# A change to a kernel

A Trainium2 kernel in Tile. Each change is traced through the code before it is run; then its result is given, and at the end why.

## The inputs

From the reference program:

~~~python
D_MODEL = 1024
BATCH = 1
SEQ = 1024
DEPTH = 2
BRANCH_W = D_MODEL // 2
N_BRANCHES = 3
POOL_WINDOWS = (2, 4, 8, 16)
POOL_GROUPS = 4
POOL_GROUP_W = BRANCH_W // POOL_GROUPS
RET_HEADS = 4
RET_HEAD_DIM = BRANCH_W // RET_HEADS
RET_CHUNK = 128
ROPE_BASE = 10000.0
RWKV_HEAD_DIM = 64
RWKV_HEADS = BRANCH_W // RWKV_HEAD_DIM
RWKV_W_LORA = 64
RWKV_A_LORA = 64
RWKV_SHIFT_W = 3 * BRANCH_W + RWKV_W_LORA + RWKV_A_LORA
IN_SPLIT_SIZES = (BRANCH_W, BRANCH_W, BRANCH_W, BRANCH_W, BRANCH_W, BRANCH_W,
                  RWKV_SHIFT_W, BRANCH_W, N_BRANCHES * D_MODEL)
D_IN = sum(IN_SPLIT_SIZES)
NORM_EPS = 1e-6
RET_NORM_EPS = 1e-5
RWKV_NORM_EPS = 64e-5
kernel_name = "hybrid_pool_retention_rwkv7_gated_parallel"
_drawn_inputs = setup_inputs
def setup_inputs(seed: int = 0) -> dict:
    key = jax.random.key(seed)
    ks = jax.random.split(key, 24)
    L, D, W = DEPTH, D_MODEL, BRANCH_W
    nrm = jax.random.normal
    f32 = jnp.float32
    return {
        "x": nrm(ks[0], (BATCH, SEQ, D), f32),
        "c": nrm(ks[1], (BATCH, D), f32),
        "positions": jnp.broadcast_to(jnp.arange(SEQ, dtype=jnp.int32), (BATCH, SEQ)),
        "norm_g": 1.0 + 0.05 * nrm(ks[2], (L, D), f32),
        "w_ada": 0.5 * D ** -0.5 * nrm(ks[3], (L, D, 3 * D), f32),
        "b_ada": 0.01 * nrm(ks[4], (L, 3 * D), f32),
        "w_in": D ** -0.5 * nrm(ks[5], (L, D, D_IN), f32),
        "pool_w": POOL_GROUP_W ** -0.5 * nrm(ks[6], (L, POOL_GROUPS, POOL_GROUP_W, POOL_GROUP_W), f32),
        "pool_scale": 1.0 + 0.1 * nrm(ks[7], (L, W), f32),
        "ret_norm_g": 1.0 + 0.05 * nrm(ks[8], (L, W), f32),
        "rwkv_shift_mu": jax.random.uniform(ks[9], (L, RWKV_SHIFT_W), f32),
        "rwkv_w0": jax.random.uniform(ks[10], (L, W), f32, -6.0, 1.0),
        "rwkv_w2": 0.5 * RWKV_W_LORA ** -0.5 * nrm(ks[11], (L, RWKV_W_LORA, W), f32),
        "rwkv_a0": 0.1 * nrm(ks[12], (L, W), f32),
        "rwkv_a2": 0.5 * RWKV_A_LORA ** -0.5 * nrm(ks[13], (L, RWKV_A_LORA, W), f32),
        "rwkv_k_k": 0.85 + 0.05 * nrm(ks[14], (L, W), f32),
        "rwkv_k_a": 1.0 + 0.05 * nrm(ks[15], (L, W), f32),
        "rwkv_r_k": 0.1 * nrm(ks[16], (L, RWKV_HEADS, RWKV_HEAD_DIM), f32),
        "rwkv_ln_w": 1.0 + 0.05 * nrm(ks[17], (L, W), f32),
        "rwkv_ln_b": 0.01 * nrm(ks[18], (L, W), f32),
        "w_branch": W ** -0.5 * nrm(ks[19], (L, N_BRANCHES, W, D), f32),
        "w_out": D ** -0.5 * nrm(ks[20], (L, D, D), f32),
        "final_g": 1.0 + 0.05 * nrm(ks[21], (D,), f32),
    }
def setup_inputs(seed=0):
    import zlib
    import numpy as np
    out = dict(_drawn_inputs(seed))
    spreads = {}
    factors = {'b_ada': 4.673,
     'pool_scale': 3.8,
     'ret_norm_g': 7.291,
     'rwkv_w2': 7.6,
     'rwkv_a0': 8.0,
     'rwkv_k_k': 4.199,
     'rwkv_k_a': 4.306,
     'rwkv_ln_w': 6.786,
     'rwkv_ln_b': 46.861}
    for name, (base, spread) in spreads.items():
        noise = np.random.default_rng([zlib.crc32(name.encode()), seed]).standard_normal(out[name].shape)
        drawn = base * np.exp(spread * noise) if base else spread * noise
        out[name] = __import__('jax').numpy.asarray(drawn.astype(out[name].dtype))
    for name, factor in factors.items():
        out[name] = (out[name] * factor).astype(out[name].dtype)
    return out
~~~

## The kernel

This version passes the check below. Parts that the changes do not touch are left out, as marked.

~~~python
import math
from collections import deque
from contextlib import ExitStack
import concourse.bass as bass
import concourse.tile as tile
from concourse import mybir
from concourse._compat import with_exitstack
F32 = mybir.dt.float32
F32R = mybir.dt.float32r
I32 = mybir.dt.int32
AF = mybir.ActivationFunctionType
ALU = mybir.AluOpType
PSUM = bass.MemoryType.PSUM
DRAM = bass.MemoryType.DRAM
P = 128
D = 1024
T = 1024
L = 2
W = 512
HF = 512
NKT = D // P
# ... lines 22 to 47 left out
def RW(h):
    return [("k", h), ("r", h), ("v", h)]
def RT(h):
    return [("rq", h), ("rk", h), ("rv", h), ("rg", h)]
def PL(g):
    return [("pu", g), ("pg", g)]
def GT(n, *ds):
    return [("gate", n, d) for d in ds]
def BR(n, *ds):
    return [("br", n, d) for d in ds]
ITEMS = [("lora",)]
for _i in range(4):
    ITEMS += RW(_i) + PL(_i) + RT(_i) + [("wg", _i)]
for _i in range(3):
    ITEMS += GT(_i, *range(8)) + BR(_i, 0, 2, 4, 6)
ITEMS += [("out", d) for d in range(8)]
ADA = []
_n = 0
SHIFT, SCALE = {}, {}
for _c, _k in ((0, 1), (1, 1), (2, 1), (3, 1), (4, 2), (6, 2)):
    _o = sum(len(a[1]) for a in ADA)
    for _i in range(_k):
        SCALE[_c + _i], SHIFT[_c + _i] = _o + _i, _o + _k + _i
    ADA.append((_c, [8 + _c + _i for _i in range(_k)] + [_c + _i for _i in range(_k)], _n))
    _n += 4 * _k
for _c in (16, 20):
# ... lines 74 to 79 stand in the diff
    cp = ctx.enter_context(tc.tile_pool(name="cp", bufs=1))
    hp_ = ctx.enter_context(tc.tile_pool(name="hb", bufs=32))
    wp = ctx.enter_context(tc.tile_pool(name="wp", bufs=2))
    gp = ctx.enter_context(tc.tile_pool(name="gp", bufs=1))
    rp = ctx.enter_context(tc.tile_pool(name="rp", bufs=4))
    tp = ctx.enter_context(tc.tile_pool(name="tp", bufs=4))
    sp = ctx.enter_context(tc.tile_pool(name="sp", bufs=2))
    ps_a = ctx.enter_context(tc.tile_pool(name="psa", bufs=3, space=PSUM))
    ps_m = ctx.enter_context(tc.tile_pool(name="psm", bufs=2, space=PSUM))
    ps_c = ctx.enter_context(tc.tile_pool(name="psc", bufs=1, space=PSUM))
    dp = ctx.enter_context(tc.tile_pool(name="dp", bufs=1, space=DRAM))
    uid = [0]
    def gtile(s):
        return gp.tile([P, 32 * P + 8], F32, tag="G", name=nm(s))
    pin = tc.keep_in_program_order
    def nm(s):
        uid[0] += 1
        return f"{s}_{uid[0]}"
    def slot(tag, n, w=HF):
        def f(s, dt=F32):
            return tp.tile([P, w], dt, tag=tag, name=nm(s), bufs=n)
        return f
    t_rk = slot("rk", 4)
    t_lt = slot("lt", 4)
    t_ri = slot("ri", 14)
    t_mi = slot("mi", 8, HF + 16)
    t_mo = slot("mo", 4, HF + 16)
    t_vp = slot("vp", 2)
    t_cs = slot("cs", 3)
    mi = lambda s: t_mi(s)[:, 0:HF]
    mo = lambda s: t_mo(s)[:, 0:HF]
    def mx(s):
        t = ps_m.tile([P, HF], F32, tag="mx", name=nm(s))
        if len(mxq) == 2:
            behind[t.name] = mxq.popleft()
        mxq.append(t.name)
# ... lines 116 to 121 left out
    def hb(s):
        return hp_.tile([P, HF], F32R, tag="hb", name=nm(s))
    def r8(s):
        return rp.tile([P, 2048], F32, tag="r8", name=nm(s))
# ... lines 126 to 135 left out
    for l in range(L):
        v = cp.tile([P, NVEC], F32, name=f"vec{l}")
        vec.append(v)
# ... lines 139 to 145 left out
    mod = [cp.tile([P, 24], F32, name=f"mod{l}") for l in range(L)]
    acoef = [cp.tile([P, 8], F32, name=f"acoef{l}") for l in range(L)]
    omu = [cp.tile([P, 13], F32, name=f"omu{l}") for l in range(L)]
    oka = [cp.tile([P, 4], F32, name=f"oka{l}") for l in range(L)]
# ... lines 150 to 168 left out
    def cond_act():
        cth = sp.tile([P, 8], F32, tag="mn", name=nm("cth"))
# ... lines 171 to 174 left out
    def ada_load(l, g, slot_, ws, n):
        for _ in range(n):
            w = slot_("wada")
            nc.sync.dma_start(out=w, in_=w_ada[l, ADA[g][2] + len(ws)])
            ws.append(w)
    def ada(l, g, slot_, gap=2200, acc_=t_lt, ws=None):
# ... lines 181 to 183 left out
        late = ws is None
        ws = [] if late else ws
        part = acc if late else mx("ada_ps")[:, 0:W_]
        for kt in range(NKT):
            i, o = divmod(kt * W_, HF)
            if late and o == 0:
                ada_load(l, g, slot_, ws, min(i + 2, 2 * n) - len(ws))
            w = ws[i][:, o : o + W_]
            if kt == 0:
                nc.vector.tensor_scalar_mul(part, w, cact[:, 0:1])
            else:
                nc.vector.scalar_tensor_tensor(
                    part if kt < NKT - 1 else acc, w, cact[:, kt : kt + 1], part, op0=ALU.mult, op1=ALU.add
                )
            yield gap
        if late:
            yield wait(acc)
        ps = mx("adaps")
        for m in range(n):
            mmul(ps[:, m : m + 1], acc[:, m * P : (m + 1) * P], ones)
        ada_end(l, g, ps)
        yield
    def ada_end(l, g, ps):
        c, cols, _ = ADA[g]
# ... lines 208 to 219 left out
    def run(gen):
        for _ in gen:
            pass
    rope_d = dp.tile([3, P, HF], F32, name="rope_d")
    def rope_tables():
        yield 15000
        MAGIC = 12582912.0
        TWO_PI = 2.0 * math.pi
        cw, left = [], TWO_PI
        for _ in range(3):
            e = 2.0 ** (math.frexp(left)[1] - 8)
            cw.append(math.floor(left / e) * e)
            left -= cw[-1]
        cw.append(left)
# ... lines 234 to 252 stand in the diff
            for a in (n, ang):
                nc.vector.tensor_scalar(a, a, PI_F, -PI_F, op0=ALU.min, op1=ALU.max)
            nc.scalar.activation(n[0:64, :], n[0:64, :], AF.Sin)
            nc.scalar.activation(n[64:128, :], ang[64:128, :], AF.Sin)
            for r in range(2):
                nc.sync.dma_start(out=rope_d[h, 64 * r : 64 * r + 64, :], in_=n[0:64, :])
            nc.sync.dma_start(out=rope_d[2, 64 * h : 64 * h + 64, :], in_=n[64:128, :])
# ... lines 260 to 265 stand in the diff
    due = {k: 0.0 for k in names}
    clock = [0.0]
    ET = mybir.EngineType
    idle_at = {ET.DVE: 0.0, ET.Activation: 0.0, ET.Pool: 0.0}
    ready = {}
    mxq = deque()
    behind = {}
    seen = [None]
    def cost(i, e, ins, outs):
        n = max(x.free_size() for x in ins + outs)
        if e == ET.Activation:
            return 215 + 0.75 * n + 90 * (len(ins) - 1)
        if e == ET.Pool:
            return 1100 if n <= 16 and len(ins) > 1 else 260 + 2.1 * n
# ... lines 280 to 286 left out
    def settle():
        if seen[0] is None:
            return
        insts = nc.cur_bb.bb.instructions
        for j in range(seen[0], len(insts)):
            i = insts[j]
            e = i.engine
            if e not in idle_at and e != ET.PE and e != ET.SP:
                continue
            ins, outs = (
                [b for b in (getattr(x, "bass_ap", None) for x in y) if b is not None] for y in (i.ins, i.outs)
            )
            if not outs:
                continue
            t = max([ready.get(x.tensor.name, 0.0) for x in ins] + [0.0])
            base = t if any(x.space == PSUM for x in ins) else clock[0]
            if e == ET.PE:
                t = clock[0] + 280
            elif e != ET.SP:
                c = cost(i, e, ins, outs)
                idle_at[e] = max(idle_at[e], base) + c
                t = max(t + c, idle_at[e]) + 80
                for x in ins:
                    if x.space == PSUM:
                        ready[x.tensor.name] = max(ready.get(x.tensor.name, 0.0), t)
            for x in outs:
                ready[x.tensor.name] = t
        seen[0] = len(insts)
    def await_(out, *ins):
        names = [x.tensor.name for x in ins] + [behind.pop(out.tensor.name, "")]
        clock[0] = max(clock[0], *(ready.get(n, 0.0) for n in names))
    def advance(k):
        q = lanes[k]
        if not q:
            return False
        settle()
        try:
            dt = next(q[0])
        except StopIteration:
            q.popleft()
            dt = 0.0
        due[k] = max(due[k], clock[0]) + (dt or 0.0)
        return True
    def wait(*aps, spare=0.0):
        settle()
        names = [x.tensor.name if hasattr(x, "tensor") else x.name for x in aps]
        t = max(ready.get(n, 0.0) for n in names) + spare
        if len(mxq) == 2:
            t = max(t, ready.get(mxq[0], 0.0) + 600)
        return max(0.0, t - clock[0])
    def pace(limit=900.0):
        settle()
        return max(0.0, idle_at[ET.DVE] - clock[0] - limit)
    def at(*aps):
        return clock[0] + wait(*aps)
    def until(t):
        return max(0.0, t - clock[0])
    def side(*gens):
        q = [[clock[0], g] for g in gens]
        while q:
            e = min(q, key=lambda e: e[0])
            if e[0] > clock[0]:
                yield e[0] - clock[0]
                continue
            settle()
            try:
                dt = next(e[1])
            except StopIteration:
                q.remove(e)
                continue
            e[0] = max(e[0], clock[0]) + (dt or 0.0)
    def pump():
        for k in names:
            while lanes[k] and due[k] <= clock[0] and advance(k):
                pass
    def drain(*ks):
        while any(lanes[k] for k in ks):
            for k in ks:
                if lanes[k]:
                    clock[0] = max(clock[0], due[k])
                    advance(k)
    def finish(k, task):
        while task in lanes[k]:
            clock[0] = max(clock[0], due[k])
            advance(k)
    def add(k, task):
        if not lanes[k]:
            due[k] = clock[0]
        lanes[k].append(task)
        return task
    def mmul(out, lhsT, rhs, start=True, stop=True, timed=False, **kw):
        n = rhs.free_size()
        fast = rhs.dtype == F32R
        settle()
        await_(out, *(() if timed else (lhsT, rhs)))
        m = lhsT.free_size()
        clock[0] += (n + 32) / 2.4 if fast else 2 * max(n, 1.6 * m - 92, m - 16) * 0.875
        return nc.tensor.matmul(out, lhsT=lhsT, rhs=rhs, start=start, stop=stop, **kw)
    def trans(out, in_, timed=False):
        settle()
        await_(out, *(() if timed else (in_,)))
        clock[0] += 109.0
        nc.tensor.transpose(out, in_, ident)
    prog = {}
    early = [set() for _ in range(L)]
    halves = [0] * L
    posts = {}
    gleft = [24] * L
    def kept(l):
        return l + 1 == L
    def out_order(l, part):
        return (2, 3, 0, 4, 5, 1, 6, 7) if kept(l) and part else range(8)
    keep_w = {}
    def plan():
        for l in range(L):
            yield from ((l, it) for it in plan_layer(l))
# ... lines 403 to 410 stand in the diff
                done += 1
                if done < 4:
                    yield from RW(done)
# ... lines 414 to 449 stand in the diff
        if it[0] == "out" and it[1] >= 2 and kept(l):
            if it[2]:
                wready.append((it, keep_w[it[1]]))
                return
            if it[1] < 6:
                t = r8("wout")
            else:
                if it[1] == 6:
                    keep_w["G"] = gtile("wG")
                t = keep_w["G"][:, 2048 * (it[1] - 6) : 2048 * (it[1] - 5)]
        elif big:
            t = r8("wbig")
        parts = []
        for j in range(2):
            if t is not None:
                o = j * D
                hi, lo = t[:, o : o + HF].bitcast(F32R), t[:, o + HF : o + D].bitcast(F32R)
            else:
                hi = wp.tile([P, HF], F32R, tag="wh", name=nm("wh"), bufs=3)
                lo = wp.tile([P, HF], F32R, tag="wl", name=nm("wl"), bufs=3)
            raw = wp.tile([P, HF], F32, tag="wr", name=nm("wr"), bufs=3)
            nc.sync.dma_start(out=raw, in_=w_all[l, ITEMS.index(it[:2] if it[0] == "out" else it), j])
            split(raw, hi, lo)
            parts.append((hi, lo))
        if it[0] == "out":
            keep_w[it[1]] = parts
        wready.append((it, parts))
    def mm1(ps, w, k, r, start, stop):
        (whi, wlo), (rh, rl) = w, r
        for j, (a, b) in enumerate(((whi, rh), (whi, rl), (wlo, rh))):
            mmul(ps, a[:, k * P : (k + 1) * P], b, start=(start and j == 0), stop=(stop and j == 2))
            pump()
# ... lines 482 to 484 left out
    def acc_ps():
        return ps_a.tile([P, HF], F32, tag="acc", name=nm("acc"))
    def split(src, hi, lo, eng=nc.gpsimd):
        nc.scalar.copy(hi, src)
        eng.tensor_tensor(lo, src, hi.bitcast(F32), op=ALU.subtract)
    def sq_acc(acc, x, first, eng=nc.vector):
        if first:
# ... lines 492 to 499 left out
    def rstd_task(accs, res, late=True):
        n = accs[0].free_size() // P
        ps = mx("ssps")
        for i, acc in enumerate(accs):
            for j in range(n):
                mmul(
# ... lines 506 to 508 left out
        rn = sp.tile([P, 4], F32, tag="rn", name=nm("rn"))[:, 0:n]
        if late:
            nc.scalar.activation(rn, ps[:, 0:n], AF.Sqrt, bias=eps_n, scale=1.0 / D)
            nc.vector.reciprocal(rn, rn)
        else:
            nc.vector.tensor_scalar(rn, ps[:, 0:n], 1.0 / D, NORM_EPS, op0=ALU.mult, op1=ALU.add)
            nc.gpsimd.tensor_tensor(rn, rn, mhalf.to_broadcast([P, n]), op=ALU.pow)
        yield 1200
        if seen[0] is not None:
            yield wait(rn)
        bc = mx("rbc")[:, 0 : n * P]
        for j in range(n):
            mmul(bc[:, j * P : (j + 1) * P], rn[:, j : j + 1].to_broadcast([P, P]), ident)
        res.append(bc)
    def norm_task(l, xs, acc, res, wait, late):
        yield wait
        box = []
        yield from rstd_task(acc, box, False)
        for kt in range(NKT):
# ... lines 528 to 533 stand in the diff
        box = []
        yield from rstd_task(acc, box)
        if h:
            rb = t_lt("rbs")[:, sl]
            nc.scalar.copy(rb, box[0])
        n = sl.stop - sl.start
        m = HF // n
        for d in range(8):
            if d % m == 0:
                o = mo("fin")
            y = o[:, d % m * n : d % m * n + n]
            if h and d in (5, 7):
                nc.gpsimd.tensor_tensor(y, xs[d][:, sl], rb, op=ALU.mult)
            else:
                nc.vector.tensor_tensor(y, xs[d][:, sl], box[0], op=ALU.mult)
# ... lines 549 to 554 left out
    def affine_hi(l, kt, x, res, eng=None):
        nc.scalar.activation(
            x, x, AF.Identity, bias=mod[l][:, SHIFT[kt] : SHIFT[kt] + 1], scale=acoef[l][:, kt : kt + 1]
        )
        hi, lo = hb("hhi"), hb("hlo")
        if eng is nc.vector:
            nc.vector.tensor_copy(hi, x)
        else:
            nc.scalar.copy(hi, x)
        res.append((hi, lo))
    def affine_lo(x, r, eng):
        eng.tensor_tensor(r[1], x, r[0].bitcast(F32), op=ALU.subtract)
    def pool_task(l, g, u, sg):
        pw = [sp.tile([P, P], F32R, tag=f"pw{j}", name=nm("pw"), bufs=1) for j in range(2)]
        raw = mo("pwraw")[:, 0:P]
        nc.sync.dma_start(out=raw, in_=pool_w[l, g])
        split(raw, *pw)
        w = WINDOWS[g]
        XW = HF + 16
        for h in range(2):
            ux = u[h]
            cur, step = ux, 1
            while step < w:
                nxt = t_mo("pt")
                lo = 2 * step - 1
                nc.gpsimd.tensor_tensor(
                    nxt[:, lo:XW], cur[:, lo:XW], cur[:, lo - step : XW - step], op=ALU.add
                )
                cur = nxt
# ... lines 584 to 586 left out
            pin(nc.vector.scalar_tensor_tensor(
                d, cur[:, 16:XW], 1.0 / w, ux[:, 16:XW], op0=ALU.mult, op1=ALU.subtract
            ))
            if h == 0:
                o = CST["cnt"] + 16 * g
                nc.vector.tensor_tensor(d[:, 0:w], cur[:, 16 : 16 + w], cst[:, o : o + w], op=ALU.mult)
                nc.vector.tensor_tensor(d[:, 0:w], d[:, 0:w], ux[:, 16 : 16 + w], op=ALU.subtract)
            yield 2400
            dh, dl = t_mo("pdh", F32R)[:, 0:HF], t_mo("pdl", F32R)[:, 0:HF]
            split(d, dh, dl, nc.vector)
            yield 600
            yield wait(dh, dl, spare=2500)
            ps = mx("pps")
            for j, (a, b) in enumerate(((pw[0], dh), (pw[0], dl), (pw[1], dh))):
                mmul(ps, a, b, start=(j == 0), stop=(j == 2))
# ... lines 602 to 608 left out
    def layer_norm(y, n, w, eps, tile_, eng=nc.vector):
        y3 = y.rearrange("p (n w) -> p n w", w=w)
        mean = sp.tile([P, n], F32, tag="mn", name=nm("mn"))
        nc.vector.tensor_reduce(mean, y3, axis=mybir.AxisListType.X, op=ALU.add)
        nc.vector.tensor_scalar_mul(mean, mean, 1.0 / w)
        yc = tile_("yc")
        yc3 = yc.rearrange("p (n w) -> p n w", w=w)
        eng.tensor_tensor(
            yc3, y3, mean.unsqueeze(2).to_broadcast([P, n, w]), op=ALU.subtract
        )
        sq = tile_("ysq")
# ... lines 620 to 627 left out
    def ret_task(l, hd, qT, kT, vT, sg):
# ... lines 629 to 634 left out
        for h in range(2):
            cl = lambda t, c: t[:, c * P : (c + 1) * P]
            yield wait(kT[h], qT[h])
# ... lines 638 to 643 left out
            yield wait(kT[h])
# ... lines 645 to 647 left out
            kt = mo("rkt")
            nc.scalar.activation(kt, ps, AF.Copy, scale=tl)
            yield 900
            yield wait(vT[h])
# ... lines 652 to 657 left out
            yield wait(kt, vt, spare=1000)
# ... lines 659 to 671 left out
            yield wait(sm, vt, *(x for x in R if x is not None), spare=1500)
# ... lines 673 to 682 left out
            yield wait(yn, spare=3000)
# ... lines 684 to 696 left out
    def rwkv_task(l, hp, kT, rT, vp, lt, lw):
# ... lines 698 to 705 left out
        Z = r8("Z").rearrange("p (c n) -> p c n", n=P)
# ... lines 707 to 712 left out
        def prepare(h):
            cr = slice(8 * h, 8 * h + 8)
            yield wait(*lt[h])
            pss = [mx("lw"), cyt()]
            lora_mm(pss, lw, hc, lt[h])
            sg = t_ri("sg")
            nc.scalar.activation(sg, pss[0], AF.Tanh, bias=vv(l, "w0", hp), scale=0.5)
            yield 400
            aT = t_ri("aT")
            nc.scalar.activation(aT, pss[1], AF.Tanh, bias=vv(l, "a0", hp), scale=0.5)
            sq = t_ri("ksq")
            nc.scalar.activation(sq, kT[h], AF.Square, scale=vv(l, "k_k", hp))
            sqh = t_ri("ksh", F32R)
            nc.scalar.copy(sqh, sq)
            sql = t_ri("ksl", F32R)
            nc.vector.tensor_tensor(sql, sq, sqh.bitcast(F32), op=ALU.subtract)
            Lc = t_ri("Lc")
            for c in range(8):
                if c % 2 == 0:
                    yield pace()
                cc = slice(c * CH, (c + 1) * CH)
                nc.vector.tensor_tensor_scan(Lc[:, cc], one64, sg[:, cc], 0.0, op0=ALU.add, op1=ALU.add)
            yield wait(sqh, sql, spare=1000)
            nps = mx("nps")
            mmul(nps, bone, sqh, start=True, stop=False)
            mmul(nps, bone, sql, start=False, stop=True)
# ... lines 739 to 743 left out
            yield wait(Lc)
# ... lines 745 to 771 left out
            whole[h] = max(at(AR), at(BK))
# ... lines 773 to 775 left out
            rkh = t_ri("rkh", F32R)
            nc.scalar.copy(rkh, rk)
            rkl = t_ri("rkl", F32R)
            nc.gpsimd.tensor_tensor(rkl, rk, rkh.bitcast(F32), op=ALU.subtract)
            yield wait(vp[h])
            ps = mx("vt")
            for c in range(4):
                trans(ps[:, c * P : (c + 1) * P], vp[h][:, c * P : (c + 1) * P])
            for par in range(2):
                nc.scalar.copy(
                    Z[64:128, 8 * h + par : 8 * h + 8 : 2, :],
                    ps[64 * par : 64 * par + 64, :].rearrange("p (c n) -> p c n", n=P),
                )
            rks.append((rkh, rkl))
        def bonus(h):
            yield wait(*rks[h], spare=500)
            ps = mx("bon")
            mmul(ps, bone, rks[h][0], start=True, stop=False)
            mmul(ps, bone, rks[h][1], start=False, stop=True)
            bv = t_ri("bv")
            nc.vector.scalar_tensor_tensor(bv, ps, 0.5, vp[h], op0=ALU.mult, op1=ALU.mult)
# ... lines 797 to 803 stand in the diff
                for c in range(4):
                    trans(ps[:, c * P : (c + 1) * P], jt(BK, slice(0, P), c0 + c), timed=True)
                nc.scalar.copy(BKt[:, c0 : c0 + 4, :], ps.rearrange("p (c n) -> p c n", n=P))
                yield 1300
            for q in range(2):
                c0 = 8 * h + 4 * q
                gps = [mx("g"), cyt()]
                for j in range(4):
                    for hd in range(2):
                        rows = slice(64 * hd, 64 * hd + 64)
                        mmul(gps[hd][:, j * P : (j + 1) * P], jt(BK, rows, c0 + j), jt(AR, rows, c0 + j), timed=True)
                for hd in range(2):
                    u0 = 16 * hd + c0
                    nc.vector.tensor_tensor(
                        G[:, u0 : u0 + 4, :], gps[hd].rearrange("p (u n) -> p u n", n=P), rm, op=ALU.mult
                    )
                yield 2600
            yield from bonus(h)
        yield from prepare(0)
        yield from side(scores(0), prepare(1))
        yield from scores(1)
        prog[(l, hp)] = 0
        MT = r8("MT")
# ... lines 827 to 830 left out
        def back(b):
            q = slice(32 * b, 32 * b + 32)
# ... lines 833 to 835 left out
        def invert():
            for b in range(2):
                q = slice(32 * b, 32 * b + 32)
# ... lines 839 to 843 left out
                nc.scalar.copy(M[q, :], Lo[q, :])
            yield wait(two)
            M3, L3 = (x.rearrange("p (t s) -> p t s", s=32) for x in (M, Lo))
            tm = t_ri("tm")[0:64, :]
# ... lines 848 to 863 left out
        def states():
            for q in range(4):
                yield wait(G, Z)
                ps = mx("av")
                for j in range(8):
                    c, hd = 4 * q + j // 2, j % 2
                    mmul(
                        ps[0:64, j * 64 : j * 64 + 64],
                        G[64:128, 16 * hd + c, 64:128],
                        Z[64:128, c, 64 * hd : 64 * hd + 64],
                    )
                nc.scalar.copy(AV[:, q * HF : (q + 1) * HF], ps[0:64, :])
                yield 1500
        yield from side(states(), invert())
        yield pace()
        back(1)
        whole[1] = at(G)
        yield until(start[0] + 400)
        left = []
        for q in range(2):
            ps = mx("m1")
            for u in range(16):
                uu = 16 * q + u
                mmul(ps[32:64, u * 32 : u * 32 + 32], G[0:32, uu, 96:128], T13[:, uu, :], timed=True)
            nc.scalar.copy(T1[32:64, q * HF : (q + 1) * HF], ps[32:64, :])
            left.append(max(whole[1], at(MT)) + 300)
# ... lines 890 to 903 left out
        yield wait(G)
        SS = [sp.tile([P, P], F32, tag="S", name=nm("S"), bufs=2) for _ in range(2)]
        for S in SS:
            nc.gpsimd.memset(S, 0.0)
        yield wait(MT, *SS)
        yout = []
        for c in range(16):
# ... lines 911 to 930 left out
            yield wait(xst)
# ... lines 932 to 937 left out
            yield wait(Z)
# ... lines 939 to 946 left out
            for hd in range(2):
                cols = slice(64 * hd, 64 * hd + 64)
                mmul(
# ... lines 950 to 953 left out
                    skip_group_check=True,
# ... lines 955 to 957 left out
            yield wait(Sn)
# ... lines 959 to 962 left out
    def rwkv_post(l, hp, h, yn, bv):
        yield 6500
        yield wait(yn, spare=3000)
        ps = mx("yt")
# ... lines 967 to 988 left out
    def rotary(ps, h, dst):
# ... lines 990 to 994 left out
        lo, hi = ps[0:64, :], ps[64:128, :]
        t = mo("rot")
        nc.vector.tensor_tensor(dst, ps, rope[h], op=ALU.mult)
# ... lines 998 to 1007 left out
        raw = wp.tile([P, W], F32, tag="wr", name=nm("lraw"), bufs=3)
# ... lines 1009 to 1013 left out
        nc.scalar.activation(s, ps, AF.Tanh, scale=0.5)
        nc.vector.scalar_tensor_tensor(s, s, 1.0, ps, op0=ALU.add, op1=ALU.mult)
    def evac(item, ps, h):
# ... lines 1017 to 1025 left out
        elif kind in ("k", "r", "v"):
# ... lines 1027 to 1061 left out
        elif kind in ("pg", "rg"):
# ... lines 1063 to 1071 left out
        elif kind in ("rq", "rk"):
# ... lines 1073 to 1088 left out
    xin = [[], []]
# ... lines 1090 to 1093 left out
        for kt in kts:
# ... lines 1095 to 1099 left out
        for kt in kts:
# ... lines 1101 to 1127 left out
        for kt in kts:
# ... lines 1129 to 1133 left out
    def affine(h, kt):
        x = xin[h][kt]
        b, a = mod[0][:, SHIFT[kt] : SHIFT[kt] + 1], acoef[0][:, kt : kt + 1]
        hi, lo = hb("hhi"), hb("hlo")
        nc.scalar.activation(hi, x, AF.Identity, bias=b, scale=a)
        nc.scalar.activation(x, x, AF.Identity, bias=b, scale=a)
        h_cur[h].append((hi, lo))
    def low(eng, h, kt):
        hi, lo = h_cur[h][kt]
        eng.tensor_tensor(lo, xin[h][kt], hi.bitcast(F32), op=ALU.subtract)
    wraw = {}
    def wdma(j, *tiles):
        for i in tiles:
            if j == 0:
                wbig.append(r8("wbig"))
            wraw[j, i] = wp.tile([P, HF], F32, tag="wr", name=nm("wr"), bufs=3)
            nc.sync.dma_start(out=wraw[j, i], in_=w_all[0, i, j])
    def wsp(j, *tiles):
        for i in tiles:
            o = j * D
            hi, lo = wbig[i][:, o : o + HF].bitcast(F32R), wbig[i][:, o + HF : o + D].bitcast(F32R)
# ... lines 1155 to 1164 left out
        for _ in range(n):
            next(g)
    with tc.manual_schedule(engines={ET.PE, ET.DVE, ET.Activation, ET.Pool}):
# ... lines 1168 to 1172 left out
        def both(kt, eng=None):
# ... lines 1174 to 1176 left out
        def astep(g, nxt=None):
# ... lines 1178 to 1190 left out
        for g, n in ((2, 4), (3, 2)):
            for _ in range(n):
                w = wp.tile([P, HF], F32, tag=("wh", "wl")[_ % 2], name=nm("wada"), bufs=3)
                ada_load(0, g, lambda _: w, aw[g], 1)
# ... lines 1195 to 1226 left out
        acc6[0] = [acc_ps() for _ in range(3)]
        mms(0, 0)
        normed(1, 2, 3)
        acc6[1] = [ps_c.tile([P, HF], F32, tag="ch", name=nm("acc")), cyt(), cyt()]
# ... lines 1231 to 1263 left out
        astep(5)
        mms(0, 4)
        mms(1, 4)
        normed(1, 6, 7, eng=V)
        mms(0, 5)
        mms(1, 5, 0, 1)
        steps(gs[5], 1)
        mms(1, 5, 2)
        both(6, V)
        both(7, V)
        wprep(True)
        wprep()
        mms(0, 6)
        mms(0, 7)
# ... lines 1278 to 1283 stand in the diff
        evac(FIRST[i], acc6[0][i], 0)
    for i in range(3):
        evac(FIRST[i], acc6[1][i], 1)
    wprep()
    setup_rest()
    add("mix", rope_tables())
    late_ada = [(0, g) for g in (6, 7)] + [(1, g) for g in range(8)]
    for l in range(L):
        if l:
            enter_layer(l)
        hs = h_cur
        def in_tile(ws, h):
            ps = acc_ps()
            for j in range(2):
                mm3(ps, ws[j], hs[h][4 * j : 4 * j + 4], j == 0, j == 1)
            return ps
        def in_tile2(ws):
            pss = [acc_ps(), acc_ps()]
            for j in range(2):
                for h in range(2):
                    mm3(pss[h], ws[j], hs[h][4 * j : 4 * j + 4], j == 0, j == 1)
            return pss
        if l:
            first = [wready.popleft() for _ in range(3)]
            assert [it for it, _ in first] == FIRST
            for h in range(2):
                finish("norm", ntask[h])
                for it, ws in first:
                    if h == 1 and it == first[0][0]:
                        wprep()
# ... lines 1314 to 1319 stand in the diff
        wready.popleft()
        drain("rwkv", "mix")
        gate_ada = []
        add("ada", iter([6000]))
        while late_ada:
# ... lines 1325 to 1330 stand in the diff
            if (n, h) in ((0, 0), (1, 1)):
                return [t_ri("oz") for _ in range(8)]
            if (n, h) in ((0, 1), (2, 0)):
                return [mi("oy") for _ in range(8)]
            G = gtile("oG")
            return [G[:, i * HF : (i + 1) * HF] for i in range(8)]
        def load_o(n, h):
            at_ = slots_o(n, h)
            for kt in range(4):
                o = mo("ol")
                nc.sync.dma_start(out=o, in_=od[l][n, kt, h])
                hi, lo = (x.bitcast(F32R) for x in at_[2 * kt : 2 * kt + 2])
                split(o, hi, lo)
                osplit[n][h].append((hi, lo))
                yield 1250
        gs_free = [t_ri] * 6 + [t_rk] * 4 + [t_vp] * 2 + [t_cs] * 2
        gs_used = {}
        def gate_tile(key):
            gs_used[key] = gs_free.pop(0)
            gates[key] = gs_used[key]("gs")
            return gates[key]
        brs = deque((n, d) for n in range(3) for d in (0, 2, 4, 6))
        def prefetch():
# ... lines 1354 to 1360 stand in the diff
                            nc.sync.dma_start(out=gate_tile((n, d, h)), in_=gd[n, d, h])
        osplit = [[[], []] for _ in range(3)]
        unsplit = deque()
        otask = {}
        def next_o(n, h):
            if n < 3:
                otask[n, h] = add("norm", load_o(n, h))
        for nh in ((0, 0), (0, 1), (1, 0)):
            next_o(*nh)
        mt = [r8("mrg") for _ in range(4)]
        merged = [[None, None] for _ in range(8)]
        while wready[0][0][0] != "out":
            it, ws = wready.popleft()
            prefetch()
            wprep()
            if it[0] == "wg":
                for h, ps in enumerate(in_tile2(ws)):
                    evac(it, ps, h)
            elif it[0] == "gate":
                n, d = it[1], it[2]
                gleft[l] -= 1
                for h, ps in enumerate(in_tile2(ws)):
                    nc.scalar.activation(gate_tile((n, d, h)), ps, AF.Tanh, scale=0.5)
            else:
                n, d0 = it[1], it[2]
                assert brs.popleft() == (n, d0)
                if (n, d0) == (1, 4):
                    next_o(2, 0)
                for d, h in [(d, h) for h in range(2) for d in (d0, d0 + 1)]:
                    finish("norm", otask[n, h])
                    if d0 == 6 and (d, h) == (d0, 1):
                        next_o(n + 1, 1)
                    ps = acc_ps()
                    mm3(ps, ws[d - d0], osplit[n][h], True, True)
                    o = (d % 2) * T + h * HF
                    m = mt[d // 2][:, o : o + HF]
                    s = gates.pop((n, d, h))
# ... lines 1398 to 1402 left out
                    gs_free.append(gs_used.pop((n, d, h)))
                    merged[d][h] = m
                    if n == 2:
                        unsplit.append((d, h))
                    while unsplit and gleft[l] == 0:
                        d_, h_ = unsplit.popleft()
                        a, b = hb("mhi"), hb("mlo")
                        split(merged[d_][h_], a, b, nc.vector)
                        merged[d_][h_] = (a, b)
        if l:
            drain("ada")
        for task in gate_ada:
            finish("ada", task)
        h_next = [[], []]
        ntask = [None, None]
        if l + 1 < L:
            parts = [(0, slice(0, HF)), (1, slice(0, HF))]
        else:
            parts = [(0, slice(0, HF)), (1, slice(0, HF // 2)), (1, slice(HF // 2, HF))]
        for part, (h, sl) in enumerate(parts):
            if sl.start == 0:
                xs = [None] * 8
                acc = t_rk("ssum")
            for i, d in enumerate(out_order(l, part)):
                it, ws = wready.popleft()
                assert it == ("out", d, part)
                last = (i, h) == (7, 1)
                while last and len(wready) < 3 and l + 1 < L:
                    wprep(big=True)
                if not last:
                    wprep()
                    if kept(l) and part:
                        while len(wready) < 2 and wready[-1][0][:2] != ("out", 7):
                            wprep()
                if sl.start == 0:
                    xr = (mi if h == 0 else t_ri if d < 7 else t_rk)("xres")
                    src = xT if l == 0 else xd[0]
                    nc.sync.dma_start(out=xr, in_=src[d, h])
                    xs[d] = xr
                xr = xs[d][:, sl]
                ps = acc_ps()[:, 0 : xr.free_size()]
# ... lines 1444 to 1461 left out
            if l + 1 < L:
                drain("ada")
# ... lines 1464 to 1466 left out
        drain("norm") if l + 1 == L else None
        h_cur = h_next
def _pack(inputs):
# ... lines 1470 to 1507 left out
    ws = []
    wa = wa.reshape(L, 8, P, 24, P)
    for _, cols, _ in ADA:
# ... lines 1511 to 1521 left out
    ws = []
    for it in ITEMS:
# ... lines 1524 to 1538 left out
    w_all = np.stack(ws, axis=1).reshape(L, len(ITEMS), P, 2, HF)
# ... lines 1540 to 1560 left out
~~~

## The check

Each version is built for the chip and then run in the instruction-level simulator with its race detector on. The run must end, and the outputs must be finite and agree with the reference within bounds. A version can fail by a data race, a semaphore race, a deadlock, NaN or inf, wrong values, a read of memory that it has not written, or a refusal by the build. The simulator fills memory that was never written with NaN and refuses most reads of bytes that still belong to an earlier tile. Tile gives a tile its slot at its first write; tiles of one tag take their slots in the order in which the code first writes them, while other ready work may be reordered; a deadlock over slots is found when the kernel is built.

## Change 1, to the kernel above

~~~diff
--- before.py
+++ after.py
@@ -74,6 +74,7 @@
     ADA.append((_c, [_c + _i for _i in range(4)], _n))
     _n += 8
 FIRST = [("lora",), ("k", 0), ("r", 0)]
+EARLY = (4, 6, 8, 10, 12)
 @with_exitstack
 def trunk_kernel(ctx, tc, xT, cvec, pos, vecs, consts, w_ada, w_all, pool_w, lora_w, out):
     nc = tc.nc
@@ -234,19 +235,19 @@
         PI_F = 3.1415925
         for h in range(2):
             s = slice(h * HF, (h + 1) * HF)
-            pi = t_ri("posi", I32)
+            pi = t_mi("posi", I32)[:, 0:HF]
             tc.keep_in_program_order(nc.sync.dma_start(out=pi, in_=pos[:, s].to_broadcast([P, HF])))
-            ang = t_ri("ang")
+            ang = mi("ang")
             nc.vector.tensor_copy(ang, pi)
             nc.vector.tensor_scalar_mul(ang, ang, cs("freq"))
-            n = t_ri("nrot")
+            n = mi("nrot")
             for big in (4096.0, 1.0):
                 nc.vector.tensor_scalar(n, ang, 1.0 / (TWO_PI * big), MAGIC, op0=ALU.mult, op1=ALU.add)
                 nc.vector.tensor_scalar_sub(n, n, MAGIC)
                 for cc in cw:
                     nc.vector.scalar_tensor_tensor(ang, n, -cc * big, ang, op0=ALU.mult, op1=ALU.add)
                 yield 6000
-            m = t_ri("over")
+            m = mi("over")
             nc.vector.tensor_scalar_add(n, ang, math.pi / 2)
             nc.vector.tensor_scalar(m, n, math.pi, -TWO_PI, op0=ALU.is_gt, op1=ALU.mult)
             nc.vector.tensor_tensor(n, n, m, op=ALU.add)
@@ -260,6 +261,7 @@
             yield 6000
     xd = [dp.tile([8, 2, P, HF], F32, name=f"xd{l}") for l in range(1)]
     gd = dp.tile([3, 8, 2, P, HF], F32, name="gd")
+    hd = [dp.tile([8, 2, P, HF], F32, name=f"hd{l}") for l in range(L)]
     od = [dp.tile([3, 4, 2, P, HF], F32, name=f"od{l}") for l in range(L)]
     names = ("norm", "post", "rwkv", "mix", "ada")
     lanes = {k: deque() for k in names}
@@ -403,8 +405,7 @@
     def plan_layer(l):
         yield from [("lora",)] + RW(0)
         pools = deque(PL(i) for i in range(4))
-        pre = deque(GT(0, *range(8)) + GT(1, 0, 1, 4, 5, 6, 7) + GT(2, 2, 3, 4, 5, 6, 7, 0, 1) + GT(1, 2, 3))
-        late = deque([("wg", 0), ("wg", 1), ("wg", 2)])
+        gates = deque(GT(0, *range(8)) + GT(1, *range(8)) + GT(2, *range(8)))
         done = 0
         while done < 4 or prog.get((l, 3), 0) < 13 or pools or halves[l] < 15:
             if done < 4 and prog.get((l, done), -1) >= 0:
@@ -414,36 +415,31 @@
                 yield from RT(done - 1)
             elif pools and 4 - len(pools) <= done and len(lanes["mix"]) < 2:
                 yield from pools.popleft()
-            elif pre or late:
-                q = late if late and (done == 4 and prog.get((l, 3), -1) >= 0 or not pre) else pre
-                it = q.popleft()
-                early[l].add(it)
-                yield it
-            elif pools:
-                yield from pools.popleft()
-            elif done < 4:
-                done += 1
-                if done < 4:
-                    yield from RW(done)
-                yield from RT(done - 1)
+            elif 24 - len(gates) < EARLY[done]:
+                yield gates.popleft()
             else:
-                break
+                yield ("idle",)
         yield ("merge",)
-        seq = GT(1, 2, 3) + BR(0, 0, 2, 4, 6) + [("wg", 0), ("wg", 1)]
-        seq += GT(1, 0, 1) + BR(1, 0) + [("wg", 2), ("wg", 3)] + BR(1, 2) + GT(1, 4, 5) + BR(1, 4)
-        seq += GT(1, 6, 7) + BR(1, 6)
-        seq += GT(2, 0, 1) + BR(2, 0) + GT(2, 2, 3) + BR(2, 2) + GT(2, 4, 5, 6, 7) + BR(2, 4, 6)
-        yield from [it for it in seq if it not in early[l]]
+        for _ in range(2 + len(gates) % 2):
+            yield gates.popleft()
+        rest = list(gates) + [("wg", i) for i in range(4)]
+        yield ("forms", [(rest[i], rest[i + 1]) for i in range(0, len(rest), 2)])
+        for n in range(3):
+            yield from BR(n, 0, 2, 4, 6)
         for part in range(2 + (l + 1 == L)):
             yield from [("out", d, part) for d in out_order(l, part)]
     planner = plan()
     assert [next(planner)[1] for _ in range(3)] == FIRST
     wready = deque()
     def wprep(big=False):
+        if wready and wready[-1][0][0] == "forms":
+            return
         for l, it in planner:
-            if it != ("merge",):
+            if it[0] not in ("merge", "idle", "forms"):
                 break
             wready.append((it, None))
+            if it[0] != "merge":
+                return
         else:
             return
         t = None
@@ -528,6 +524,7 @@
             nc.vector.tensor_tensor(xs[kt], xs[kt], box[0], op=ALU.mult)
             affine_hi(l, kt, xs[kt], res, nc.vector if kt % 2 == 0 else nc.scalar)
             affine_lo(xs[kt], res[kt], nc.gpsimd if late and kt % 2 == 0 else nc.vector)
+            nc.sync.dma_start(out=hd[l][kt, late], in_=xs[kt])
         yield 0
     def final_task(xs, acc, h, sl):
         yield 2500
@@ -797,7 +794,7 @@
             bvs.append(bv)
         whole = [0.0, 0.0]
         def scores(h):
-            yield until(whole[h] + 1000)
+            yield max(until(whole[h] + 1000), wait(Z))
             for q in range(2):
                 ps = mx("bt")
                 c0 = 8 * h + 4 * q
@@ -1278,6 +1275,9 @@
         mms(1, 6)
         mms(1, 7)
     seen[0] = len(nc.cur_bb.bb.instructions)
+    for h in range(2):
+        for kt in range(8):
+            nc.sync.dma_start(out=hd[0][kt, h], in_=xin[h][kt])
     L_ = (0, {}, {}, [])
     L_[3].extend(lora_load(0))
     for i in range(3):
@@ -1314,6 +1314,11 @@
                     evac(it, in_tile(ws, h), h)
         while wready[0][0] != ("merge",):
             it, ws = wready.popleft()
+            if ws is None:
+                clock[0] = max(clock[0], min((due[k] for k in names if lanes[k]), default=0.0))
+                pump()
+                wprep()
+                continue
             wprep()
             for h, ps in enumerate(in_tile2(ws)):
                 evac(it, ps, h)
@@ -1325,6 +1330,137 @@
             task = add("ada", ada(*late_ada.pop(0), t_lt))
             if len(gate_ada) < 2:
                 gate_ada.append(task)
+        TT = [[] for _ in range(4)]
+        raws = []
+        def load_h(kt, tile_):
+            for k, h in ((kt, 0), (kt, 1), (kt + 4, 0), (kt + 4, 1)):
+                x = (next(tile_) if kt == 2 else tile_)("traw")
+                nc.sync.dma_start(out=x, in_=hd[l][k, h])
+                raws.append(x)
+        def form(f, room):
+            sub = lambda o, x, y: nc.vector.tensor_tensor(o, x, y, op=ALU.subtract)
+            for kt in range(4):
+                b11, b12, b21, b22 = raws[4 * kt : 4 * kt + 4]
+                if f == 0:
+                    sub(b11, b12, b11)
+                elif f == 1:
+                    sub(b12, b22, b12)
+                    sub(b22, b22, b11)
+                elif f == 3:
+                    sub(b21, b21, b22)
+                x = (b11, b22, b12, b21)[f]
+                hi, lo = room(kt)
+                split(x, hi, lo, nc.vector if kt % 2 else nc.gpsimd)
+                TT[f].append((hi, lo))
+                yield 1300
+        for kt in range(4):
+            load_h(kt, mi if kt < 2 else t_ri if kt == 3 else iter((t_vp, t_vp, t_cs, t_cs)))
+        def roomy(n):
+            t = []
+            def room(kt):
+                if n == 2:
+                    if kt == 0:
+                        t.append(gtile("T"))
+                    o = 2 * kt * HF
+                elif n < 2:
+                    if kt % 2 == 0:
+                        t.append(r8("T"))
+                    o = kt % 2 * D
+                else:
+                    return hb("thi"), hb("tlo")
+                return t[-1][:, o : o + HF].bitcast(F32R), t[-1][:, o + HF : o + D].bitcast(F32R)
+            return room
+        tasks = [add("norm", form(f, roomy(f))) for f in range(3)]
+        while wready[0][0][0] != "forms":
+            it, ws = wready.popleft()
+            wprep()
+            for h, ps in enumerate(in_tile2(ws)):
+                evac(it, ps, h)
+        pairs = wready.popleft()[0][1]
+        tasks.append(add("norm", form(3, roomy(3))))
+        drain("post")
+        def loads(i):
+            a, b = pairs[i]
+            r = []
+            for it, j in ((a, 0), (b, 0), (b, 1), (a, 1)):
+                r.append((mi if i % 2 else t_rk)("wraw"))
+                nc.sync.dma_start(out=r[-1], in_=w_all[l, ITEMS.index(it), j])
+            return r
+        def wsplit(x):
+            hi = wp.tile([P, HF], F32R, tag="wh", name=nm("wh"), bufs=3)
+            lo = wp.tile([P, HF], F32R, tag="wl", name=nm("wl"), bufs=3)
+            split(x, hi, lo)
+            return hi, lo
+        def wforms():
+            def comb(x, y, op):
+                t = t_ri("wsum")
+                nc.vector.tensor_tensor(t, x, y, op=op)
+                return t
+            nxt = loads(0)
+            for i in range(len(pairs)):
+                a11, a21, a22, a12 = nxt
+                yield wsplit(a11)
+                s1 = comb(a21, a22, ALU.add)
+                yield wsplit(s1)
+                s2 = comb(s1, a11, ALU.subtract)
+                yield wsplit(s2)
+                yield wsplit(a12)
+                yield wsplit(comb(a11, a21, ALU.subtract))
+                yield wsplit(comb(a12, s2, ALU.subtract))
+                if i + 1 < len(pairs):
+                    nxt = loads(i + 1)
+                yield wsplit(a22)
+        ready_w = deque()
+        source = wforms()
+        def prod(ps, b, first):
+            while len(ready_w) < 3:
+                w = next(source, None)
+                if w is None:
+                    break
+                ready_w.append(w)
+            if len(ready_w) == 1:
+                wprep()
+            w = ready_w.popleft()
+            settle()
+            if not first:
+                clock[0] = max(clock[0], ready.get(ps.tensor.name, 0.0))
+            for k in range(4):
+                ks = slice(k * P, (k + 1) * P)
+                for j, (x, y) in enumerate(((w[0], b[k][0]), (w[0], b[k][1]), (w[1], b[k][0]))):
+                    mmul(ps, x[:, ks], y, start=first and k + j == 0, stop=k == 3 and j == 2, skip_group_check=True)
+                    pump()
+        b11, b21, b22 = hs[0][0:4], hs[0][4:8], hs[1][4:8]
+        t_cc = t_ri
+        for p, (ia, ib) in enumerate(pairs):
+            last = p + 1 == len(pairs)
+            ca = acc_ps()
+            prod(ca, b11, True)
+            cd, cb = acc_ps(), acc_ps()
+            nc.scalar.copy(cb, ca)
+            for f in range(1 if p == 0 else 0):
+                finish("norm", tasks[0])
+            prod(cd, TT[0], True)
+            s5 = t_cc("s5")
+            nc.scalar.copy(s5, cd)
+            if p == 0:
+                finish("norm", tasks[1])
+            prod(cb, TT[1], False)
+            s2 = t_cc("s2")
+            nc.scalar.copy(s2, cb)
+            prod(ca, b21, False)
+            evac(ia, ca, 0)
+            if p == 0:
+                finish("norm", tasks[2])
+            prod(cb, TT[2], False)
+            nc.vector.tensor_tensor(s5, cb, s5, op=ALU.add)
+            evac(ib, s5, 1)
+            prod(cd, b22, False)
+            nc.vector.tensor_tensor(s2, cd, s2, op=ALU.add)
+            evac(ia, s2, 1)
+            if p == 0:
+                finish("norm", tasks[3])
+            prod(cb, TT[3], False)
+            evac(ib, cb, 0)
         merged = None
         gates = {}
         def slots_o(n, h):
@@ -1354,7 +1490,7 @@
             for j in range(min(2, len(brs))):
                 n, d0 = brs[j]
                 for d in (d0, d0 + 1):
-                    if ("gate", n, d) in early[l] and (n, d, 0) not in gates:
+                    if (n, d, 0) not in gates:
                         if j and len(gs_free) < 7:
                             return
                         for h in range(2):
~~~

### Trace

**Step 1. Hunks in order.**
- `EARLY` is a new tuple of five, indexed by `done` 0..4.
- `rope_tables`: `posi`, `ang`, `nrot`, `over` move from tag `ri` (14) to `mi` (8).
- `hd`: two DRAM tiles `[8,2,P,HF]`.
- `plan_layer`: one queue of 24 gates, new `idle` and `forms` items. `wprep` learns both.
- `norm_task`: DMA of `xs[kt]` to `hd[l][kt, late]`.
- `scores`: a delay that also counts `Z`.
- Prologue: 16 DMAs `xin[h][kt]` to `hd[0]`.
- Main loop: an idle branch.
- New block: `load_h`, `form`, `roomy`, `wforms`, `prod` and the pair loop. It uses tags `mi`, `ri`, `vp`, `cs`, `rk`, `r8`, `G`, `hb`, `wh`, `wl`, `acc`.
- `prefetch`: the test on `early[l]` goes.

**Step 2. Does the algebra give the four blocks?** `raws` per kt is (kt,0),(kt,1),(kt+4,0),(kt+4,1), so b11,b12,b21,b22.
- Form 0: b11 := b12-b11 = T1.
- Form 1: b12 := b22-b12 = T3, then b22 := b22-T1 = T2, and x is b22 = T2.
- Form 2: x is b12 = T3.
- Form 3: b21 := b21-T2.

`loads` gives a11,a21,a22,a12 by `((a,0),(b,0),(b,1),(a,1))`. Yields: a11, S1=a21+a22, S2=S1-a11, a12, S3=a11-a21, S4=a12-S2, a22.

Products in order:
- ca = a11·b11, and cb is a copy of it.
- cd = S1·T1.
- cb += S2·T2.
- ca += a12·b21 gives C11, `evac(ia, ca, 0)`.
- cb += S3·T3, and s5 = cb + S1T1 gives C22, `evac(ib, s5, 1)`.
- cd += S4·b22, and s2 = cd + (P1+P6) gives C12, `evac(ia, s2, 1)`.
- cb += a22·(b21-T2) gives C21, `evac(ib, cb, 0)`.

All four are right. The seven yields meet the seven products in the same order, so `ready_w` stays aligned over pairs.

**Step 3. Does `cb` accumulate or overwrite?** `nc.scalar.copy(cb, ca)` writes PSUM, then matmuls run with `start=False`. The Trainium skill's PSUM page warns that engine writes do not set the written bits. A matmul then adds only where an earlier matmul left the bit set. Every earlier user of tag `acc` before this point in each layer writes the full `[P, HF]`, among them `in_tile2` here, and the layer-0 out phase, whose parts are `slice(0, HF)`. A `start=True` group sets the bits of all 512 columns it writes. The half-width parts come only at the end of layer 1. The bank belongs to one tile, so no other group's start clears it. In later pairs all three slots have again had full-width writes. The copied seed is added to. `ca` and `cd` resume after a `stop`, which has no effect on the bits.

**Step 4. Slots of `acc`.** Three slots. First writes in code: ca (matmul), cb (copy), cd (matmul). In the next pair `ca` takes the slot whose readers finished at `evac(ia, ca, 0)`; `cb` and `cd` have later releases, all emitted before. No reader of an old tile lies after the new tile's first write. Closed.

**Step 5. The planner.** `12` is the most that go early, so at least 12 gates remain. With 12: `range(2 + 0)` pops two, `rest` = 10 + 4 = 14, seven pairs. With an odd length three go and the rest is even, so `rest[i + 1]` never runs out. `wprep` after `merge` goes on to a gate, so the queue has a head after `wready.popleft()`. At `forms` it returns, and `wready[-1]` being `forms` stops later calls. After the `forms` pop the queue is empty; the last `prod` sees `len(ready_w) == 1` only when `source` has ended, and calls `wprep()`, which fetches `("br",0,0)`. The merge loop then finds a head.

**Step 6. Can `idle` spin for ever?** The branch moves `clock[0]` to the smallest `due` and pumps, so some lane advances while any lane is full. `done` rises with `prog`, set by the rwkv lane; pools wait for `len(lanes["mix"]) < 2`. Each is produced by a lane. The lines that raise `halves` are left out. The first four items of layer 1 are lora, k, r, v, so no idle enters `first`.

**Step 7. Slots of the T operands.** Forms 0 and 1 take two `r8` each, four of four; rwkv's `r8` tiles are finished by `drain("rwkv", "mix")`. BR weights ask for no `r8` unless `big`. Form 2 in `G`: the last run ends at 3·1024+1024 = 4096 of 4104. Form 3 asks for eight `hb` while 32 are held by `hs`. Products read `hs[0][0:4]`, `hs[0][4:8]` and `hs[1][4:8]` only, so the eight tiles of `hs[1][0:4]` end with the last `in_tile2`. Form 3 is added after that loop. The count fits exactly.

**Step 8. `mi` held by raws, then by `loads(1)`.** kt 0 and 1 fill all eight `mi`. `loads(1)` is issued in the refill of the fifth product, after `finish("norm", tasks[2])`. By then b11 (last read in form 1) and b12 (form 2) are done: 2+2 = 4 free, 4 asked. `loads(2)` uses `rk`, all of whose pair-0 readers were emitted. On `ri`: 4 raws, a few `wsum`, `s5`, `s2`; below 14. `wh`/`wl`: three ahead, the fourth reuses a slot whose matmuls are emitted. `vp` and `cs` give two each, the same number `gs_free` counts on.

**Step 9. Are `hd` bytes written before `load_h`?** Layer 0: the 16 DMAs follow `affine`, whose second activation writes `x` in place, so full h is stored. Layer 1: after `affine_hi` in place, `xs[kt]` is the same thing; `late` must be 0 for the first half and 1 for the second. The call is left out, and its use `if late and` agrees with that. Whether a tile reuses an `xin` slot before the prologue DMAs cannot be read, since the tags of `xin` are left out. Inner uses of `hd` as a loop variable or parameter are local to `scores`, `rwkv_task` and `ret_task`; `load_h` sees the list.

**Step 10. Gates through DRAM.** `prefetch` now loads every gate from `gd`. All 24 gates pass through `evac`, either early, after merge, or in pairs, with both h. The evac lines are left out, but gates from the early path were already read back from `gd`. `gs_free`: 14, then 10, 8, 6; the test `len(gs_free) < 7` is made at 10 and 8 and does not fire, and the loop over `min(2, len(brs))` items ends there. `brs[0]` always gets four. `gleft` must fall in `evac`, since the passing version's early gates reached zero that way.

**Step 11. Operand legality.** `scalar.copy(cb, ca)` is PSUM to PSUM fp32 in two banks. `tensor_tensor(s5, cb, s5)` has one PSUM input. GpSimd in `split` touches SBUF only. These are allowed.

**Step 12. Rope in `mi`.** Four tiles per half against eight slots; with rope in the mix lane, only one pool pair may join it (`len < 2`), two `pu` tiles if they are `mi`. The tags of other evacs are left out. The `scores` delay only adds `wait(Z)`, and `Z` was written in `prepare`.

**Step 13. Weighing.** No printed line shows a fault. The riskiest access is the accumulation onto the copied `cb`, closed by the full-width `start=True` groups that last used `acc`. What is left is slot pressure around `xin` and `mi` on unseen lines, which would appear as a build deadlock. The forecast is a pass.

Verdict before the run: it passes the check (chance of passing: 69 in 100).

### Result

The version passed the check. It also gave the right result on a Trainium2 chip.

## Why change 1 passed

A near version deadlocked:

~~~text
DeadlockException: Deadlock detected!
Tile wraw_1372_7830 (needed by I-7831, InstDMACopy from kernel.py::1390) is waiting for a slot of tag 'rk' of pool 'tp' (bufs=4); all of that tag's slots are held by wraw_1292_7509, wraw_1293_7511, wraw_1294_7513, wraw_1295_7515.
Tile S_2522_13801 (needed by I-13803, InstMemset from kernel.py::902) is waiting for a slot of tag 'S' of pool 'sp' (bufs=2); all of that tag's slots are held by S_2230_12088, S_2231_12089.
Tile wh_1280_7427 (needed by I-7431, InstTensorCopy from kernel.py::482) is waiting for a slot of tag 'wh' of pool 'wp' (bufs=3); all of that tag's slots are held by wh_1255_7298, wh_1258_7304, wh_1277_7421.
[cut]
~~~

From that version to this one:

~~~diff
--- before.py
+++ after.py
@@ -433,4 +433,6 @@
     wready = deque()
     def wprep(big=False):
+        if wready and wready[-1][0][0] == "forms":
+            return
         for l, it in planner:
             if it[0] not in ("merge", "idle", "forms"):
@@ -1322,7 +1324,5 @@
                 evac(it, ps, h)
         wready.popleft()
-        print("merge", uid[0])
         drain("rwkv", "mix")
-        print("drained", uid[0])
         gate_ada = []
         add("ada", iter([6000]))
@@ -1372,7 +1372,5 @@
             return room
         tasks = [add("norm", form(f, roomy(f))) for f in range(3)]
-        print("fill", uid[0], [w[0] for w in wready])
         while wready[0][0][0] != "forms":
-            print("filler", uid[0], wready[0][0])
             it, ws = wready.popleft()
             wprep()
@@ -1380,5 +1378,4 @@
                 evac(it, ps, h)
         pairs = wready.popleft()[0][1]
-        print("pairs", uid[0], pairs)
         tasks.append(add("norm", form(3, roomy(3))))
         drain("post")
~~~

The easiest place to break is the handover from gates to pairs. `wprep` fills the weight queue ahead of use, and each BR item takes two `wh` and two `wl` slots of three. Its reader stands after the pair loop, while every `wsplit` in that loop also needs `wh` and `wl`. Tiles of one tag are first written in code order (the task's rule), so a BR tile waiting for a slot blocks every later `wsplit`.

The line that keeps this right is `if wready and wready[-1][0][0] == "forms":` with its `return`. No BR item is prepared until `forms` is popped, and after that `prod` calls `wprep()` only at `len(ready_w) == 1`, when `source` has ended.

The near version lacked those two lines; the other edits only remove prints. In its message `wh_1280` waits while `wh_1255`, `wh_1258` and `wh_1277` hold all three slots. Names three apart fit the `wh`, `wl`, `wr` order in `wprep`, so these are likely two BR items, the second stuck at its second part. They precede `wraw_1292` to `wraw_1295`, likely `loads(0)`. The waits on `rk` and `S` likely follow from this.

The trace in hindsight. Step 5 decided it: it quotes the `forms` return as what stops later `wprep` calls. It did not join this to the three `wh` slots; step 8 says "three ahead, the fourth reuses a slot", which holds only because no BR tile sits there. Steps 6, 9, 10 and 12 rested on left-out lines: `halves`, the `xin` tags, the call with `late`, and `evac`. The pass settles the simulator's side of these doubts, and no slot deadlock was found at build. The seeded `cb` sum of step 3 is confirmed by the simulator, and separately by the right result on the chip.

To carry over. When a change adds a new user of a small weight tag between the prefetch and its reader, check how far the prefetch can run ahead and whether its held slots, plus first-write order, leave the new user any.
